# Emission of the PE warm-up filler matmuls in a list-scheduled two-layer hybrid mixer and MoE kernel

A Trainium2 kernel in Tile, reviewed for correctness before it was run.

## The reference

~~~python
import jax
import jax.numpy as jnp
from jax import lax
import numpy as np
D_MODEL = 1024
BATCH = 1
SEQ = 1024
DEPTH = 2
D_MIX = D_MODEL
GROUP_WIDTH = D_MIX // 4
MLA_V_DIM = 64
MLA_HEADS = GROUP_WIDTH // MLA_V_DIM
MLA_NOPE_DIM = 64
MLA_ROPE_DIM = 32
MLA_QK_DIM = MLA_NOPE_DIM + MLA_ROPE_DIM
MLA_Q_LORA = 3 * D_MODEL // 16
MLA_KV_LORA = D_MODEL // 8
ROPE_THETA = 10000.0
ATTN_BLOCK = 128
POOL_WINDOWS = (2, 4, 8, 16)
POOL_GROUP = GROUP_WIDTH // len(POOL_WINDOWS)
HGRN_DK = 64
HGRN_DV = 64
HGRN_HEADS = GROUP_WIDTH // HGRN_DV
HGRN_CHUNK = 128
CONV_CH = GROUP_WIDTH
CONV_K = 31
N_EXPERT_GROUPS = 4
EXPERTS_PER_GROUP = 8
N_EXPERTS = N_EXPERT_GROUPS * EXPERTS_PER_GROUP
TOP_K = 2
D_EXPERT = D_MODEL // 2
MOE_BLOCK = 128
EPS = 1e-6
IN_SIZES = (MLA_Q_LORA, MLA_KV_LORA, MLA_ROPE_DIM, GROUP_WIDTH,
            HGRN_HEADS * HGRN_DK, HGRN_HEADS * HGRN_DK, HGRN_HEADS * HGRN_DV, HGRN_HEADS * HGRN_DV,
            2 * CONV_CH)
IN_COLS = sum(IN_SIZES)
IN_OFFSETS = tuple(int(v) for v in np.cumsum(IN_SIZES)[:-1])
kernel_name = 'hybrid_parallel_heads_hmoe'
def rms_norm(x, g):
    xf = x.astype(jnp.float32)
    y = xf * lax.rsqrt(jnp.mean(xf * xf, axis=-1, keepdims=True) + EPS)
    return (y * g.astype(jnp.float32)).astype(x.dtype)
def layer_norm(x, g, b):
    xf = x.astype(jnp.float32)
    mu = jnp.mean(xf, axis=-1, keepdims=True)
    var = jnp.mean(jnp.square(xf - mu), axis=-1, keepdims=True)
    y = (xf - mu) * lax.rsqrt(var + EPS)
    return (y * g.astype(jnp.float32) + b.astype(jnp.float32)).astype(x.dtype)
def rope_tables(positions):
    half = MLA_ROPE_DIM // 2
    inv_freq = ROPE_THETA ** (-jnp.arange(half, dtype=jnp.float32) / half)
    ang = positions.astype(jnp.float32)[..., None] * inv_freq
    return jnp.cos(ang)[:, :, None, :], jnp.sin(ang)[:, :, None, :]
def apply_rope(x, cos, sin):
    x1, x2 = jnp.split(x, 2, axis=-1)
    cos = cos.astype(x.dtype)
    sin = sin.astype(x.dtype)
    return jnp.concatenate([x1 * cos - x2 * sin, x1 * sin + x2 * cos], axis=-1)
def causal_attention(q, k, v):
    B, S, H, Dq = q.shape
    nb = S // ATTN_BLOCK
    qb = q.reshape(B, nb, ATTN_BLOCK, H, Dq).transpose(1, 0, 2, 3, 4)
    starts = jnp.arange(nb, dtype=jnp.int32) * ATTN_BLOCK
    kpos = jnp.arange(S, dtype=jnp.int32)
    scale = MLA_QK_DIM ** -0.5
    def block(args):
        qi, st = args
        s = jnp.einsum('bqhd,bkhd->bhqk', qi, k).astype(jnp.float32) * scale
        qpos = st + jnp.arange(ATTN_BLOCK, dtype=jnp.int32)
        s = jnp.where(kpos[None, :] <= qpos[:, None], s, -1e30)
        p = jax.nn.softmax(s, axis=-1).astype(v.dtype)
        return jnp.einsum('bhqk,bkhd->bqhd', p, v)
    o = lax.map(block, (qb, starts))
    return o.transpose(1, 0, 2, 3, 4).reshape(B, S, H, v.shape[-1])
def mla_mixer(cq, ckv, krope, cos, sin, q_a_g, w_uq, kv_a_g, w_ukv, q_g, k_g):
    B, S, _ = cq.shape
    q = (rms_norm(cq, q_a_g) @ w_uq).reshape(B, S, MLA_HEADS, MLA_QK_DIM)
    kv = (rms_norm(ckv, kv_a_g) @ w_ukv).reshape(B, S, MLA_HEADS, MLA_NOPE_DIM + MLA_V_DIM)
    k_nope, v = jnp.split(kv, [MLA_NOPE_DIM], axis=-1)
    k_rope = jnp.broadcast_to(krope[:, :, None, :], (B, S, MLA_HEADS, MLA_ROPE_DIM))
    k = jnp.concatenate([k_nope, k_rope], axis=-1)
    q = rms_norm(q, q_g)
    k = rms_norm(k, k_g)
    q = jnp.concatenate([q[..., :MLA_NOPE_DIM], apply_rope(q[..., MLA_NOPE_DIM:], cos, sin)], axis=-1)
    k = jnp.concatenate([k[..., :MLA_NOPE_DIM], apply_rope(k[..., MLA_NOPE_DIM:], cos, sin)], axis=-1)
    o = causal_attention(q, k, v)
    return o.reshape(B, S, MLA_HEADS * MLA_V_DIM)
def pool_mixer(u, w_pool, scale):
    B, S, _ = u.shape
    uf = u.astype(jnp.float32).reshape(B, S, len(POOL_WINDOWS), POOL_GROUP)
    cs = jnp.cumsum(uf, axis=1)
    t1 = jnp.arange(1, S + 1, dtype=jnp.float32)
    outs = []
    for gi, w in enumerate(POOL_WINDOWS):
        csg = cs[:, :, gi]
        lag = jnp.pad(csg, ((0, 0), (w, 0), (0, 0)))[:, :S]
        mean = (csg - lag) / jnp.minimum(t1, w)[None, :, None]
        outs.append(mean - uf[:, :, gi])
    pooled = jnp.stack(outs, axis=2).astype(u.dtype)
    y = jnp.einsum('bsgc,gcd->bsgd', pooled, w_pool)
    return y.reshape(B, S, GROUP_WIDTH) * scale
def gated_recurrence_chunked(q, k, v, logf):
    B, S, H, DK = q.shape
    DV = v.shape[-1]
    nc = S // HGRN_CHUNK
    def to_chunks(a):
        return a.reshape(B, nc, HGRN_CHUNK, H, a.shape[-1]).transpose(1, 0, 3, 2, 4)
    causal = jnp.tril(jnp.ones((HGRN_CHUNK, HGRN_CHUNK), dtype=bool))
    def step(state, inp):
        qc, kc, vc, lc = inp
        b = jnp.cumsum(lc, axis=2)
        o_inter = jnp.einsum('bhtd,bhdv->bhtv', qc * jnp.exp(b), state)
        diff = b[:, :, :, None, :] - b[:, :, None, :, :]
        decay = jnp.exp(jnp.where(causal[:, :, None], diff, -jnp.inf))
        a = jnp.einsum('bhtd,bhtsd,bhsd->bhts', qc, decay, kc)
        o_intra = jnp.einsum('bhts,bhsv->bhtv', a, vc)
        b_last = b[:, :, -1:, :]
        new_state = jnp.exp(b_last[:, :, 0, :])[..., None] * state + \
            jnp.einsum('bhsd,bhsv->bhdv', kc * jnp.exp(b_last - b), vc)
        return new_state, o_inter + o_intra
    state0 = jnp.zeros((B, H, DK, DV), jnp.float32)
    _, o = lax.scan(step, state0, (to_chunks(q), to_chunks(k), to_chunks(v), to_chunks(logf)))
    return o.transpose(1, 0, 3, 2, 4).reshape(B, S, H, DV)
def hgrn2_mixer(hq, hf, hi, hg, lb, out_g):
    B, S, _ = hq.shape
    q = jax.nn.silu(hq.astype(jnp.float32)).reshape(B, S, HGRN_HEADS, HGRN_DK)
    zf = hf.astype(jnp.float32).reshape(B, S, HGRN_HEADS, HGRN_DK)
    lbh = lb.reshape(HGRN_HEADS, HGRN_DK)
    logf = jnp.logaddexp(jnp.log(lbh), jnp.log1p(-lbh) + jax.nn.log_sigmoid(zf))
    k = -jnp.expm1(logf)
    v = hi.astype(jnp.float32).reshape(B, S, HGRN_HEADS, HGRN_DV)
    o = gated_recurrence_chunked(q, k, v, logf)
    g = hg.astype(jnp.float32).reshape(B, S, HGRN_HEADS, HGRN_DV)
    o = rms_norm(o, out_g) * jax.nn.silu(g)
    return o.reshape(B, S, GROUP_WIDTH).astype(hq.dtype)
def conformer_conv_mixer(u2, dw_w, dw_b, ln_g, ln_b):
    a, gate = jnp.split(u2, 2, axis=-1)
    u = a * jax.nn.sigmoid(gate)
    u = lax.conv_general_dilated(
        u, dw_w[:, None, :].astype(u.dtype), window_strides=(1,), padding=[(CONV_K - 1, 0)],
        dimension_numbers=('NWC', 'WIO', 'NWC'), feature_group_count=CONV_CH) + dw_b
    u = layer_norm(u, ln_g, ln_b)
    return jax.nn.silu(u)
def token_mixer(h, cos, sin, lb, w_in, q_a_g, w_uq, kv_a_g, w_ukv, q_g, k_g, w_pool, pool_scale,
                hgrn_out_g, dw_w, dw_b, ln_g, ln_b, w_out):
    z = h @ w_in
    cq, ckv, krope, u_pool, hq, hf, hi, hg, u_conv = jnp.split(z, list(IN_OFFSETS), axis=-1)
    y_mla = mla_mixer(cq, ckv, krope, cos, sin, q_a_g, w_uq, kv_a_g, w_ukv, q_g, k_g)
    y_pool = pool_mixer(u_pool, w_pool, pool_scale)
    y_hgrn = hgrn2_mixer(hq, hf, hi, hg, lb, hgrn_out_g)
    y_conv = conformer_conv_mixer(u_conv, dw_w, dw_b, ln_g, ln_b)
    y = jnp.concatenate([y_mla, y_pool, y_hgrn, y_conv], axis=-1)
    return y @ w_out
def hierarchical_moe(h, rg_w, rg_b, re_w, re_b, w1, w3, w2):
    B, S, D = h.shape
    N = B * S
    xf = h.reshape(N, D)
    g_logits = (xf @ rg_w).astype(jnp.float32) + rg_b
    g_prob = jax.nn.softmax(g_logits, axis=-1)
    g_idx = jnp.argmax(g_logits, axis=-1).astype(jnp.int32)
    g_w = jnp.take_along_axis(g_prob, g_idx[:, None], axis=-1)
    e_logits = ((xf @ re_w).astype(jnp.float32) + re_b).reshape(N, N_EXPERT_GROUPS, EXPERTS_PER_GROUP)
    e_logits = jnp.take_along_axis(e_logits, g_idx[:, None, None], axis=1)[:, 0]
    top_l, top_i = lax.top_k(e_logits, TOP_K)
    e_w = jax.nn.softmax(top_l, axis=-1) * g_w
    expert_id = (g_idx[:, None] * EXPERTS_PER_GROUP + top_i).reshape(-1).astype(jnp.int32)
    weight = e_w.reshape(-1)
    token = jnp.repeat(jnp.arange(N, dtype=jnp.int32), TOP_K)
    A = N * TOP_K
    order = jnp.argsort(expert_id)
    e_sorted = expert_id[order]
    tok_sorted = token[order]
    w_sorted = weight[order]
    counts = jax.ops.segment_sum(jnp.ones((A,), jnp.int32), expert_id, num_segments=N_EXPERTS)
    start = jnp.cumsum(counts) - counts
    padded = (counts + MOE_BLOCK - 1) // MOE_BLOCK * MOE_BLOCK
    padded_end = jnp.cumsum(padded)
    padded_start = padded_end - padded
    dest = padded_start[e_sorted] + jnp.arange(A, dtype=jnp.int32) - start[e_sorted]
    n_rows = (-(-A // MOE_BLOCK) + N_EXPERTS) * MOE_BLOCK
    n_blocks = n_rows // MOE_BLOCK
    row_tok = jnp.full((n_rows,), N, jnp.int32).at[dest].set(tok_sorted)
    row_w = jnp.zeros((n_rows,), jnp.float32).at[dest].set(w_sorted)
    blk_start = jnp.arange(n_blocks, dtype=jnp.int32) * MOE_BLOCK
    blk_expert = jnp.minimum(jnp.searchsorted(padded_end, blk_start, side='right'), N_EXPERTS - 1)
    x_pad = jnp.concatenate([xf, jnp.zeros((1, D), xf.dtype)], axis=0)
    def run_block(args):
        toks, wts, e = args
        xb = x_pad[toks]
        hb = jax.nn.silu(xb @ w1[e]) * (xb @ w3[e])
        return (hb @ w2[e]) * wts[:, None].astype(xb.dtype)
    yb = lax.map(run_block, (row_tok.reshape(n_blocks, MOE_BLOCK), row_w.reshape(n_blocks, MOE_BLOCK), blk_expert))
    y = jnp.zeros((N + 1, D), h.dtype).at[row_tok].add(yb.reshape(n_rows, D).astype(h.dtype))
    return y[:N].reshape(B, S, D)
def setup_inputs(seed: int = 0) -> dict:
    key = jax.random.key(seed)
    ks = jax.random.split(key, 32)
    f32 = jnp.float32
    L, D = DEPTH, D_MODEL
    def nrm(k, shape, scale):
        return jax.random.normal(k, shape, f32) * scale
    def gain(k, shape):
        return 1.0 + 0.02 * jax.random.normal(k, shape, f32)
    return {
        'x': nrm(ks[0], (BATCH, SEQ, D), 1.0),
        'c': nrm(ks[1], (BATCH, D), 1.0),
        'positions': jnp.arange(SEQ, dtype=jnp.int32)[None, :] + jax.random.randint(ks[2], (BATCH, 1), 0, 4096, dtype=jnp.int32),
        'w_ada': nrm(ks[3], (L, D, 6 * D), 0.5 * D ** -0.5),
        'b_ada': nrm(ks[4], (L, 6 * D), 0.02),
        'norm1_g': gain(ks[5], (L, D)),
        'norm2_g': gain(ks[6], (L, D)),
        'w_in': nrm(ks[7], (L, D, IN_COLS), D ** -0.5),
        'q_a_norm_g': gain(ks[8], (L, MLA_Q_LORA)),
        'w_uq': nrm(ks[9], (L, MLA_Q_LORA, MLA_HEADS * MLA_QK_DIM), MLA_Q_LORA ** -0.5),
        'kv_a_norm_g': gain(ks[10], (L, MLA_KV_LORA)),
        'w_ukv': nrm(ks[11], (L, MLA_KV_LORA, MLA_HEADS * (MLA_NOPE_DIM + MLA_V_DIM)), MLA_KV_LORA ** -0.5),
        'q_norm_g': gain(ks[12], (L, MLA_QK_DIM)),
        'k_norm_g': gain(ks[13], (L, MLA_QK_DIM)),
        'w_pool': nrm(ks[14], (L, len(POOL_WINDOWS), POOL_GROUP, POOL_GROUP), POOL_GROUP ** -0.5),
        'pool_scale': 1.0 + 0.1 * jax.random.normal(ks[15], (L, GROUP_WIDTH), f32),
        'hgrn_lb_logits': nrm(ks[16], (DEPTH, HGRN_HEADS * HGRN_DK), 1.0),
        'hgrn_out_norm_g': gain(ks[17], (L, HGRN_DV)),
        'conv_dw_w': nrm(ks[18], (L, CONV_K, CONV_CH), CONV_K ** -0.5),
        'conv_dw_b': nrm(ks[19], (L, CONV_CH), 0.02),
        'conv_ln_g': gain(ks[20], (L, CONV_CH)),
        'conv_ln_b': nrm(ks[21], (L, CONV_CH), 0.02),
        'w_out': nrm(ks[22], (L, D_MIX, D), D_MIX ** -0.5),
        'router_group_w': nrm(ks[23], (L, D, N_EXPERT_GROUPS), D ** -0.5),
        'router_group_b': nrm(ks[24], (L, N_EXPERT_GROUPS), 0.01),
        'router_expert_w': nrm(ks[25], (L, D, N_EXPERTS), D ** -0.5),
        'router_expert_b': nrm(ks[26], (L, N_EXPERTS), 0.01),
        'w1': nrm(ks[27], (L, N_EXPERTS, D, D_EXPERT), D ** -0.5),
        'w3': nrm(ks[28], (L, N_EXPERTS, D, D_EXPERT), D ** -0.5),
        'w2': nrm(ks[29], (L, N_EXPERTS, D_EXPERT, D), D_EXPERT ** -0.5),
    }
def reference(x, c, positions, w_ada, b_ada, norm1_g, norm2_g, w_in, q_a_norm_g, w_uq, kv_a_norm_g, w_ukv,
              q_norm_g, k_norm_g, w_pool, pool_scale, hgrn_lb_logits, hgrn_out_norm_g, conv_dw_w, conv_dw_b,
              conv_ln_g, conv_ln_b, w_out, router_group_w, router_group_b, router_expert_w, router_expert_b,
              w1, w3, w2):
    cos, sin = rope_tables(positions)
    lb_cum = jnp.cumsum(jax.nn.softmax(hgrn_lb_logits.astype(jnp.float32), axis=0), axis=0)
    lower_bounds = lb_cum - lb_cum[0:1]
    c_act = jax.nn.silu(c)
    for l in range(DEPTH):
        mod = (c_act @ w_ada[l] + b_ada[l])[:, None, :]
        sh1, sc1, g1, sh2, sc2, g2 = jnp.split(mod, 6, axis=-1)
        h = rms_norm(x, norm1_g[l]) * (1 + sc1) + sh1
        x = x + g1 * token_mixer(h, cos, sin, lower_bounds[l], w_in[l], q_a_norm_g[l], w_uq[l], kv_a_norm_g[l],
                                 w_ukv[l], q_norm_g[l], k_norm_g[l], w_pool[l], pool_scale[l], hgrn_out_norm_g[l],
                                 conv_dw_w[l], conv_dw_b[l], conv_ln_g[l], conv_ln_b[l], w_out[l])
        h = rms_norm(x, norm2_g[l]) * (1 + sc2) + sh2
        x = x + g2 * hierarchical_moe(h, router_group_w[l], router_group_b[l], router_expert_w[l],
                                      router_expert_b[l], w1[l], w3[l], w2[l])
    return x
_drawn_inputs = setup_inputs
def setup_inputs(seed=0):
    import zlib
    import numpy as np
    out = dict(_drawn_inputs(seed))
    spreads = {}
    factors = {'norm1_g': 5.495,
     'norm2_g': 3.164,
     'q_a_norm_g': 8.0,
     'kv_a_norm_g': 8.0,
     'q_norm_g': 8.0,
     'k_norm_g': 8.0,
     'hgrn_lb_logits': 3.436,
     'hgrn_out_norm_g': 8.0,
     'conv_dw_b': 6.476,
     'conv_ln_g': 27.343,
     'conv_ln_b': 25.124,
     'router_group_b': 8.0,
     'router_expert_b': 6.909}
    for name, (base, spread) in spreads.items():
        noise = np.random.default_rng([zlib.crc32(name.encode()), seed]).standard_normal(out[name].shape)
        drawn = base * np.exp(spread * noise) if base else spread * noise
        out[name] = jnp.asarray(drawn.astype(out[name].dtype))
    for name, factor in factors.items():
        out[name] = (out[name] * factor).astype(out[name].dtype)
    return out
~~~

## The kernel before

This version read memory that it had not written, or went out of bounds:

~~~text
RuntimeError: Attempt to read data for sbuf tensor identb_2_283 (id: 59) accessed memory that's uninitialized
~~~

Parts that the change does not touch are left out, as marked.

~~~python
import bisect
import collections
import contextlib
import functools
import heapq
import math
import random
from collections import deque
from contextlib import ExitStack
import numpy as np
import concourse.bass as bass
import concourse.tile as tile
from concourse import bass_utils, mybir
from concourse.masks import make_identity
from concourse.tensor_handle import PSumTensorHandle, SBTensorHandle
from concourse._compat import with_exitstack
F32 = mybir.dt.float32
F32R = mybir.dt.float32r
BF16 = mybir.dt.bfloat16
I32 = mybir.dt.int32
U32 = mybir.dt.uint32
U8 = mybir.dt.uint8
AF = mybir.ActivationFunctionType
ALU = mybir.AluOpType
AX = mybir.AxisListType
PSUM = bass.MemoryType.PSUM
DRAM = bass.MemoryType.DRAM
P = 128
S = 1024
D = 1024
L = 2
NT = S // P
KT = D // P
NE = 32
FE = 512
EPS = 1e-6
NEG = -1e30
HALF = 512
TPH = HALF // P
LEVELS = (128, 64, 32, 16, 8, 4, 2)
BIG = float(1 << 20)
MAXOVER = 16
NSLOT = 39
NRING = 7
NHP = 2
NMM = 5
LANES = 4
QK_SPARE = 4
WO_SPARE = 4
RES0 = 14
RES = 10
SPLIT_AHEAD = 3
H2 = "ACT"
NFIRST = 2
NWFIRST = 1
NAHEAD = 4
ADA = {
# ... lines 58 to 60 left out
IDLE = 0.5
LAG = ({}, {})
QK_GATE = (("conv", 1), ("yhgrn", 1))
IN_ORD = ("hq conv hv mla pool", "conv hq hv mla pool")
AHEAD = 3500.0
ROUNDS = 6
REBINDS = 20
SEEDS = (0, 0, 0)
NOISE = 500.0
SLOTS = {"slot": tuple(f"s{n}" for n in range(30)), "long": tuple(f"l{n}" for n in range(16)), "bank": tuple(f"b{n}" for n in range(7))}
LOOP = True
TABLES = {AF.Exp: "exp", AF.Ln: "ln", AF.Silu: "silu", AF.Sigmoid: "sigmoid", AF.Sin: "sin"}
ENGINES = ("PE", "Activation", "DVE", "Pool", "SP")
LATENCY = {
# ... lines 75 to 79 left out
TABLE_LOAD = 1283.0
TABLE_SLACK = 1300.0
DMA_RATE = 360.0
ROWS_USED = 0.5
DMA_ISSUE = {"SP": 475.0, "Pool": 1038.0}
DMA_START = {"SP": 1100.0, "Pool": 2140.0}
DMA_DONE = 960.0
PE_TICK = 10240.0 / 3
PE_BUSY = 3340
PE_WARM = 4400
WARM_LEAD = 400.0
FILL = 216.0
PE_FORCE = 3700
FILL_RATE = 2.37
NEXT = mybir.DependencyInfo(mybir.DependencyClass.NoSync, mybir.DependencyReason.DATA)
AFTER = mybir.DependencyInfo(mybir.DependencyClass.Sync, mybir.DependencyReason.SCHED_ONLY)
class Op:
    def __init__(self, engine, method, args, kw):
        self.engine, self.method, self.args, self.kw = engine, method, args, kw
        self.outs, self.ins = [], []
        first = "out" not in kw
        for a in args:
            if isinstance(a, bass.AP):
                (self.outs if first else self.ins).append(a)
                first = False
        for n, a in kw.items():
            if isinstance(a, bass.IndirectOffsetOnAxis):
                self.ins.append(a.ap)
            elif isinstance(a, bass.AP):
                (self.outs if n in ("out", "accum_out") else self.ins).append(a)
        self.dma = "dma" in method
        self.in_order = False
        self.operands = [(a, False) for a in self.ins] + [(a, True) for a in self.outs]
@functools.lru_cache(maxsize=None)
def bits(offset, size, pattern):
# ... lines 115 to 127 left out
SIZE = {F32: 4, F32R: 4, I32: 4, U32: 4, BF16: 2, U8: 1}
# ... lines 129 to 141 left out
def dependences(I, turn_of):
    seen, holder, last_turn, before, out, pe = {}, {}, {}, {}, [], {}
    for n, op in enumerate(I):
        D = set()
        R = [(ap.tensor.name, region(ap), w) for ap, w in op.operands if not ap.tensor.name.startswith("in_")]
# ... lines 147 to 178 left out
def duration(op):
    e = op.engine
    out, src, method = op.outs[0], op.ins, op.method
    N = max(a.free_size() for a in (*src, out))
    if e == "Activation":
        more = len(op.outs) - 1 + sum(s.free_size() == 1 for s in src[1:])
        return 0.833 * N + (51.5 if str(src[0].space) == bass.MemoryType.PSUM else 94) + 93 * more
    if e == "DVE":
# ... lines 187 to 191 left out
        wide = [s for s in src if s.free_size() >= max(2, N // 2)]
        fast = not any(str(s.space) == bass.MemoryType.PSUM for s in (*wide, out)) and len(wide) < 2 and (method == "tensor_copy" or scalar)
        if method == "tensor_copy" and wide and str(wide[0].space) != bass.MemoryType.PSUM:
            fast = True
# ... lines 196 to 205 left out
def pe_duration(op):
    w, mv = op.ins
    N, M, K = op.outs[0].free_size(), w.free_size(), w.ap[0][1]
# ... lines 209 to 220 left out
def shares_port(op):
# ... lines 222 to 226 left out
    if len(chip) > 1:
        return True
    near = all(str(a.space) != bass.MemoryType.PSUM for a in (*op.ins, *op.outs))
    return near and bool(chip) and op.method in ("tensor_copy", "tensor_scalar")
class Schedule:
    def __init__(self, I, turn_of, in_order, shared):
# ... lines 233 to 237 left out
        self.uses = {}
        for k, op in enumerate(I):
            for name in dict.fromkeys(ap.tensor.name for ap, _ in op.operands):
                if name in shared:
# ... lines 242 to 247 left out
        last = {}
        for k, op in enumerate(I):
            if self.dma[k]:
                if not op.in_order:
                    continue
                q = "load"
            elif in_order[k]:
                q = self.E[k]
            else:
                continue
            if q in last:
                if last[q] not in self.D[k]:
# ... lines 260 to 262 left out
        self.dur, self.transfer, self.pe = [0.0] * n, [0.0] * n, {}
        for k, op in enumerate(I):
            e = self.E[k]
            if self.dma[k]:
# ... lines 267 to 276 left out
        self.port = [shares_port(op) for op in I]
        self.table = [TABLES.get(op.args[2]) if op.method == "activation" else None for op in I]
        self.share(())
    def delay(self, i, k):
# ... lines 281 to 298 left out
    def bind(self, got, slots, kinds_of, resident, kept):
# ... lines 300 to 320 left out
        for a, name, b in sorted(times):
            if name in resident:
                continue
            kinds = [q for q in kinds_of[name] if free[q]]
            if not kinds:
# ... lines 326 to 343 left out
    def critical(self):
        key = [0.0] * self.n
        for k in range(self.n - 1, -1, -1):
            b = max((key[s] + t for s, t, _ in self.after[k]), default=0.0)
            key[k] = b + self.dur[k] + ((DMA_START["SP"] + self.transfer[k]) if self.dma[k] else 0.0)
        return key
    def pick(self, waiting, ready, free, limit):
        best = None
        for r in ENGINES:
# ... lines 353 to 356 left out
            else:
                continue
            s = max(s, limit.get(r, 0.0))
            if best is None or s < best[0]:
                best = (s, r)
        return best
    def forward(self, key):
# ... lines 364 to 373 left out
        columns = collections.defaultdict(float)
        table, fillers = None, []
        port = 0.0
        for _ in range(n):
            s, r = self.pick(waiting, ready, free, {"SP": queue - AHEAD}) or (0.0, None)
            if r is None:
                return None
            W, A = waiting[r], ready[r]
            while W and W[0][0] <= s:
                k = heapq.heappop(W)[1]
                heapq.heappush(A, (-key[k], k))
            k = heapq.heappop(A)[1]
            d = dur[k]
            if r == "Activation":
                f = self.table[k]
                if f not in (None, table) and table is not None:
                    skipped, other = [], None
                    while A and len(skipped) < 12 and key[k] + A[0][0] < TABLE_SLACK:
                        x = heapq.heappop(A)
                        if self.table[x[1]] in (None, table):
                            other = x[1]
                            break
                        skipped.append(x)
                    for x in skipped:
                        heapq.heappush(A, x)
                    if other is not None:
                        heapq.heappush(A, (-key[k], k))
                        k, d, f = other, dur[other], self.table[other]
                if f not in (None, table):
                    d += TABLE_LOAD
                    table = f
            if r == "SP" and s > max(free[r], at[k]) + 20:
                held.append(k)
            s = max(s, at[k])
            if r == "PE":
                d, load, one, cols = self.pe[k]
                while fillers is not None and order[r]:
                    t = pe_end
                    tick, part = divmod(t, PE_TICK)
                    slow = 1 + (columns[int(tick) - 1] < PE_BUSY)
                    if t + FILL * slow > s:
                        least = columns[int(tick)] + (PE_TICK - part - FILL) * FILL_RATE
                        if slow > 1 or least > PE_FORCE or t + 2 * FILL < s:
                            break
                        s = t + FILL
                        fillers.append(t)
                        pe_end, last_pass = s, FILL
                        columns[int(pe_end // PE_TICK)] += 512
                        continue
                    if columns[int(tick)] >= PE_WARM * (part + WARM_LEAD) / PE_TICK:
                        pe_end, last_pass = t + FILL, 0.0
                        continue
                    fillers.append(t)
                    pe_end, last_pass = t + FILL * slow, FILL
                    columns[int(pe_end // PE_TICK)] += 512
                x = max(0.0, load - (s - pe_end) - last_pass) if s < pe_end + load else 0.0
                if columns[int(s // PE_TICK) - 1] < PE_BUSY:
                    d, x = d * 2, x * 2
                s += x
                last_pass, pe_end = one, s + d
                columns[int(pe_end // PE_TICK)] += cols
            if self.port[k]:
                s = max(s, port)
                port = s + d
            start[k] = s
            end = free[r] = s + d
            order[r].append(k)
            if self.dma[k]:
                x = max(s + DMA_START[r], queue)
                end = queue = x + self.transfer[k]
                span[k] = (x, end)
            for q, t, chained in self.after[k]:
                at[q] = max(at[q], s if chained else end + t)
                left[q] -= 1
                if not left[q]:
                    heapq.heappush(waiting[self.E[q]], (at[q], q))
        return max(*free.values(), queue), order, start, held, span, fillers
    def backward(self, key):
        n, dur = self.n, self.dur
        left = [len(a) for a in self.after]
        at, fin = [0.0] * n, [0.0] * n
        waiting, ready = {r: [] for r in ENGINES}, {r: [] for r in ENGINES}
        free = dict.fromkeys(ENGINES, 0.0)
        queue = port = 0.0
        for k in range(n):
            if not left[k]:
                heapq.heappush(waiting[self.E[k]], (0.0, k))
        for _ in range(n):
            s, r = self.pick(waiting, ready, free, {}) or (0.0, None)
            if r is None:
                return None
            W, A = waiting[r], ready[r]
            while W and W[0][0] <= s:
                k = heapq.heappop(W)[1]
                heapq.heappush(A, (-key[k], k))
            k = heapq.heappop(A)[1]
            s = max(s, at[k])
            if self.port[k]:
                s = max(s, port)
                port = s + dur[k]
            if self.dma[k]:
                queue = max(at[k], queue) + self.transfer[k]
                issued = free[r] + dur[k]
                e = max(queue + DMA_START[r], issued)
                free[r] = issued if issued > e - 600 else e
            else:
                e = free[r] = s + dur[k]
            fin[k] = e
            for q, t, chained in self.before[k]:
                at[q] = max(at[q], 0.0 if chained else e + t)
                left[q] -= 1
                if not left[q]:
                    heapq.heappush(waiting[self.E[q]], (at[q], q))
        return fin
def solve(S, first, slots, kinds_of, resident, kept, seed):
    rnd = random.Random(seed)
    S.share(first)
    key, got = S.critical(), None
    for _ in range(ROUNDS):
        g = S.forward(key)
        key = S.backward(g[2])
        if got is None or g[0] < got[0]:
            got = g
    best = None
    for _ in range(REBINDS):
        bound = S.bind(got, slots, kinds_of, resident, kept)
        if bound is None:
            got = best[0]
            continue
        where, lines = bound
        S.share(lines)
        start, here = got[2], None
        for _ in range(3):
            key = S.backward(start)
            g = key and S.forward([k + rnd.uniform(-NOISE, NOISE) for k in key])
            if g is None:
                break
            start = g[2]
            if here is None or g[0] < here[0]:
                here = g
        if here is None:
            got = best[0]
            continue
        got = here
        if best is None or got[0] < best[0][0]:
            best = got, where
        elif got[0] > 1.02 * best[0][0]:
            got = best[0]
    return best
class Engine:
    def __init__(self, program, name, real):
        self.program, self.name, self.real = program, name, real
    def __getattr__(self, method):
        def call(*args, **kw):
            args = [a if isinstance(a, bass.AP) or not hasattr(a, "ap") or not callable(a.ap) else a.ap() for a in args]
            op = Op(self.name, method, args, kw)
            if self.program.direct:
                return self.program.make(op)
            op.in_order = self.program.in_order
            self.program.ops.append(op)
        return call
class Program:
    def __init__(self, tc):
        self.tc, self.nc = tc, tc.nc
        self.vector, self.scalar, self.gpsimd = (Engine(self, n, e) for n, e in (("DVE", tc.nc.vector), ("Activation", tc.nc.scalar), ("Pool", tc.nc.gpsimd)))
        self.tensor, self.sync = Engine(self, "PE", tc.nc.tensor), Engine(self, "SP", tc.nc.sync)
        self.engines = {e.name: e.real for e in (self.vector, self.scalar, self.gpsimd, self.tensor, self.sync)}
        self.direct = self.in_order = False
        self.ops = []
        self.made_of = {}
        self.real = {}
        self.views = {}
    @contextlib.contextmanager
    def ordered(self):
        self.in_order = True
        yield
        self.in_order = False
    def tile(self, name, shape, dt, space, make):
        handle = (PSumTensorHandle if space == PSUM else SBTensorHandle)(name, shape, dt)
        self.made_of[name] = make
        return handle.ap()
    def true(self, x):
        if isinstance(x, bass.IndirectOffsetOnAxis):
            return bass.IndirectOffsetOnAxis(ap=self.true(x.ap), axis=x.axis)
        if not isinstance(x, bass.AP) or x.tensor.name not in self.made_of:
            return x
        name = x.tensor.name
        if name not in self.real:
            self.real[name] = self.made_of[name](name)
        if (name, x.dtype) not in self.views:
            a = self.real[name]
            self.views[name, x.dtype] = (a if x.dtype == a.dtype else a.bitcast(x.dtype)).tensor
        return bass.AP(self.views[name, x.dtype], x.offset, x.ap)
    def make(self, op):
        f = getattr(self.engines[op.engine], op.method)
        return f(*(self.true(a) for a in op.args), **{n: self.true(a) for n, a in op.kw.items()})
    def emit(self, I, got, filler):
        _, order, start, held, span, fillers = got
        made = {}
        I, start, order = list(I), list(start), dict(order)
        for t in fillers:
            order["PE"] = order["PE"] + [len(I)]
            I.append(filler)
            start.append(t)
        order["PE"] = sorted(order["PE"], key=lambda k: start[k])
        with self.nc.allow_non_contiguous_dma(reason="small weights by channel"):
            for k in sorted(range(len(I)), key=lambda k: (start[k], k)):
                self.make(I[k])
                made[k] = self.nc.cur_bb.bb.instructions[-1]
        for l in order.values():
            for a, b in zip(l, l[1:]):
                self.tc.add_manual_dep(made[b], made[a].name, NEXT, reason="order")
        done = sorted((x[1], k) for k, x in enumerate(span) if x)
        for k in held:
            j = bisect.bisect_right(done, (start[k] - DMA_DONE + 80, len(I))) - 1
            if j >= 0 and start[done[j][1]] < start[k]:
                self.tc.add_manual_dep(made[k], made[done[j][1]].name, AFTER, reason="queue")
@with_exitstack
def hybrid_parallel_heads_hmoe(ctx: ExitStack, tc: tile.TileContext, d, out):
    nc = Program(tc)
    counter = [0]
    turn_of, turns = {}, {}
    def new(pool, shape, dt, tag, bufs=None):
        counter[0] += 1
        kw = {} if bufs is None else {"bufs": bufs}
        name = f"{tag}_{counter[0]}"
        n = turns.get((id(pool), tag), 0)
        turns[id(pool), tag] = n + 1
        turn_of[name] = (id(pool), tag, n % (bufs or 1))
        return nc.tile(name, shape, dt, None, lambda name: pool.tile(shape, dt, tag=tag, name=name, **kw))
    cp = ctx.enter_context(tc.tile_pool(name="const", bufs=1, side="left"))
    dp = ctx.enter_context(tc.tile_pool(name="dram", bufs=1, space=DRAM))
    pp = ctx.enter_context(tc.tile_pool(name="psum", bufs=1, space=PSUM))
    smp = ctx.enter_context(tc.tile_pool(name="small", bufs=1, side="left"))
    ap = ctx.enter_context(tc.tile_pool(name="arena", bufs=1, side="right", reuse_waits="tile"))
    def ctile(shape, dt, tag):
        return new(cp, shape, dt, tag)
    class Clock:
        PER = {"DVE": 1.05, "Activation": 0.84, "Pool": 2.2}
        def __init__(self):
            self.seen = 0
            self.last = 0.0
            self.floor = 0.0
            self.busy = {}
            self.access = {}
            self.free_at = {}
            self.before = {}
        def cost(self, op):
            e = op.engine
            out = op.outs[0]
            n = out.free_size()
            if op.dma:
                return min(out.nbytes(), op.ins[0].nbytes()) / 358.0, 2100.0
            if e == "PE":
                return max(25.0, n / 2.4 * ((2 if op.method == "transpose" else 4) if op.ins[1].dtype == F32 else 1)), 170.0
            n = max([n] + [a.free_size() for a in op.ins])
            per = self.PER.get(e, 1.0)
            if e == "Pool" and op.method in ("memset", "tensor_copy"):
                per = 1.0
            if e == "Pool" and op.kw.get("op") == ALU.pow:
                per = 165.0
            return n * per + 65, 180.0
        def place(self, op, t0):
            e = op.engine
            dur, lat = self.cost(op)
            start = self.floor
            marks = []
            for w, l in ((True, op.outs), (False, op.ins)):
                for ap in l:
                    name = ap.tensor.name
                    if str(ap.space) == bass.MemoryType.DRAM and name.startswith("in_"):
                        continue
                    p = ap.ap[0][0]
                    lo = ap.offset % p if p and str(ap.space) != bass.MemoryType.DRAM else ap.offset
                    hi = lo + 1 + sum(s * (c - 1) for s, c in (ap.ap[1:] if str(ap.space) != bass.MemoryType.DRAM else ap.ap))
                    start = max(start, self.before.get(name, 0.0))
                    for a, b, end, wr in self.access.get(name, ()):
                        if (w or wr) and a < hi and lo < b:
                            start = max(start, end)
                    marks.append((name, lo, hi, w))
            if op.dma:
                e = "DMA"
            B = self.busy.setdefault(e, [])
            at = len(B)
            i = bisect.bisect_left(B, (start, 0.0))
            if i and B[i - 1][1] > start:
                start = B[i - 1][1]
            while i < len(B) and B[i][0] < start + dur:
                start = max(start, B[i][1])
                i += 1
            B.insert(i, (start, start + dur))
            end = start + dur + lat
            for name, lo, hi, w in marks:
                l = self.access.setdefault(name, [])
                if w and len(l) > 8:
                    l[:] = [x for x in l if not (lo <= x[0] and x[1] <= hi and x[2] <= end)]
                l.append((lo, hi, end, w))
                g = slot_of.get(name, turn_of.get(name))
                if g is not None:
                    self.free_at[g] = max(self.free_at.get(g, 0.0), end)
            return end if e != "DMA" else t0
        def advance(self):
            for op in nc.ops[self.seen :]:
                self.last = self.place(op, self.last)
            self.seen = len(nc.ops)
    clock = Clock()
    slot_of = {}
    kinds_of = {}
    freed = set()
    where = {}
    spare = {}
    class Arena:
        def __init__(self, prefix, n, space):
            self.line = deque(f"{prefix}{i}" for i in range(n))
            self.held = {}
            self.space = space
        def __call__(self, shape, dt=F32, name="t"):
            counter[0] += 1
            name = f"{name}_{counter[0]}"
            size = int(np.prod(shape[1:])) * SIZE[dt]
            pool = pp if self.space == PSUM else ap
            kinds_of[name] = ("bank",) if self.space == PSUM else ("slot", "long") if size <= 4096 else ("long",)
            if nc.direct:
                s = where[name] = next(spare[q] for q in kinds_of[name] if spare[q]).popleft()
                tag = None
            else:
                clock.advance()
                tag = slot_of[name] = self.line.popleft()
                clock.before[name] = clock.free_at.get(tag, 0.0)
            t = nc.tile(name, shape, dt, self.space, lambda name: pool.tile(shape, dt, tag=where[name], name=name, bufs=1))
            self.held[name] = tag
            return t
        def free(self, *tiles):
            for t in tiles:
                name = t.tensor.name
                tag = self.held.pop(name)
                if nc.direct:
                    spare[next(q for q, l in SLOTS.items() if where[name] in l)].append(where[name])
                else:
                    freed.add(name)
                    self.line.append(tag)
    mm = qp = Arena("mm", NMM, PSUM)
    hp = Arena("hp", NHP, PSUM)
    def bank(cls):
        return cls([P, 512], F32, "ps")
    def until(cond):
        first = True
        while not cond():
            yield first
            first = None
    def need(*pairs):
        yield from until(lambda: all(len(a.line) >= n for a, n in pairs))
    def weave(streams):
        clock.advance()
        base = clock.last
        live = [[t * 1e3 + base, n, g] for n, (t, g) in enumerate(streams)]
        stuck = set()
        def key(s):
            return (s[0] + 1e3 * LAG[part[0] % 2].get(s[2].gi_code.co_name, 0.0), s[1])
        while live:
            ready = [s for s in live if s[1] not in stuck]
            assert ready, "no stream can go on"
            s = min(ready, key=key)
            now = clock.last = s[0]
            try:
                cost = next(s[2])
            except StopIteration:
                live.remove(s)
                stuck.clear()
                clock.advance()
                continue
            if cost is None or cost is True:
                if cost:
                    stuck.clear()
                    clock.advance()
                    s[0] = clock.last
                stuck.add(s[1])
                continue
            clock.advance()
            s[0] = clock.last
            if s[0] == now:
                s[0] += cost * 1e3 * IDLE
            for o in live:
                if o[1] in stuck:
                    o[0] = max(o[0], now)
            stuck.clear()
    in_order = []
    resident = {}
    part = [0]
    def written():
        return len(nc.ops)
    def begin_part():
        clock.advance()
        clock.floor = clock.last = max((b[-1][1] for b in clock.busy.values()), default=0.0)
        nc.ops.clear()
        clock.seen = 0
    def end_part():
        clock.advance()
        I = list(nc.ops)
        S = Schedule(I, turn_of, [any(a <= k < b for a, b in in_order) for k in range(len(I))], slot_of)
        in_order.clear()
        lines = collections.defaultdict(list)
# ... lines 776 to 798 left out
    warm = nc.tile("warm", [P, 512], F32, PSUM, lambda name: pp.tile([P, 512], F32, tag=name, name=name, bufs=1))
# ... lines 800 to 848 left out
    nc.vector.tensor_copy(cmaskt, tm5)
    for i, B in enumerate(LEVELS):
        h = B // 2
        tm4 = temp([P, 64], F32)
# ... lines 853 to 932 left out
    xd = [dp.tile([S, D], F32, tag=f"xd{l}", name=f"xd{l}") for l in range(L)]
    hd = [dp.tile([S, D], F32, tag=f"hd{l}", name=f"hd{l}") for l in range(L)]
    yd = [dp.tile([2 * S, D], F32, tag=f"yd{l}", name=f"yd{l}") for l in range(L)]
    md = [dp.tile([4, D], F32, tag=f"md{l}", name=f"md{l}") for l in range(L)]
    ysp = {n: [dp.tile([2, P, 2, HALF], F32, tag=f"y{n}{l}", name=f"y{n}{l}") for l in range(L)] for n in ("pool", "hgrn", "conv")}
    td = [dp.tile([P, 256], I32, tag=f"td{l}", name=f"td{l}") for l in range(L)]
    ts_ = [dp.tile([P, 256], I32, tag=f"ts{l}", name=f"ts{l}") for l in range(L)]
# ... lines 940 to 1060 left out
    def small_weights(l):
# ... lines 1062 to 1084 left out
        nc.sync.dma_start(w["n2"], d["norm2_g"][l].rearrange("(k p) -> p k", p=P))
        for j, n in enumerate(("conv_dw_b", "conv_ln_g", "conv_ln_b")):
            nc.sync.dma_start(w["cv"][:, j, :], d[n][l].rearrange("(b p) -> p b", p=P))
        nc.sync.dma_start(w["psc"], d["pool_scale"][l].rearrange("(b p) -> p b", p=P))
# ... lines 1089 to 1092 left out
        nc.sync.dma_start(w["ga"][:, 2:3], d["kv_a_norm_g"][l].rearrange("(p o) -> p o", o=1))
        for j, n in enumerate(("q_norm_g", "k_norm_g")):
            nc.sync.dma_start(w["gc"][0:64, j : j + 1], d[n][l, 0:64].rearrange("(p o) -> p o", o=1))
        nc.sync.dma_start(w["rw"][:, :, 0:4], d["router_group_w"][l].rearrange("(k p) g -> p k g", p=P))
        nc.sync.dma_start(w["rw"][:, :, 4:36], d["router_expert_w"][l].rearrange("(k p) g -> p k g", p=P))
        for j, n in enumerate(("q_norm_g", "k_norm_g")):
            nc.gpsimd.dma_start(w["gr"][:, j, :], d[n][l, 64:96].partition_broadcast(P))
        nc.gpsimd.memset(w["wp"], 0.0)
# ... lines 1101 to 1106 left out
    COLS = {"hq": (608, 512), "hv": (1120, 512), "conv": (1632, 512), "mla": (0, 352), "pool": (352, 256)}
    IN_ORDER = tuple(tuple((n, *COLS[n]) for n in o.split()) for o in IN_ORD)
# ... lines 1109 to 1147 left out
    def front(l, sw, ws, xs0, ew):
# ... lines 1149 to 1159 left out
        def norm(hf):
            yield from need((sa, 10))
            hT[hf] = [(sa([P, 2, HALF], F32R, "hTH"), sa([P, 2, HALF], F32R, "hTL")) for _ in range(KT // 2)]
            for t2 in range(TPH // 2):
                yield from need((sa, 1))
                F = sa([P, 4, 256], name="hf")
# ... lines 1166 to 1201 left out
        def chunk(hf, c0, C, feature, evac):
            n = (C // P) if feature else TPH
            W = HALF if feature else C
# ... lines 1205 to 1251 left out
        def mla_in(hf):
# ... lines 1253 to 1258 left out
            def evac(j, ps):
                i = hf * TPH + j
                z = st["z", i // 2][:, i % 2, :]
                nc.scalar.activation(z, ps[:, :352], AF.Copy)
                for a, (lo, hi) in enumerate(((0, 192), (192, 320), (320, 352))):
                    nc.scalar.activation(jk[:, : hi - lo], z[:, lo:hi], AF.Square, accum_out=st["ss"][:, i * 3 + a : i * 3 + a + 1])
            yield from chunk(hf, 0, 352, False, evac)
# ... lines 1266 to 1346 left out
        def pool_mix():
            yield from until(lambda: ("pool", 1) in done)
            N = S + 15
            for b in range(2):
# ... lines 1351 to 1355 left out
                for w in ((2, 4) if b == 0 else (2, 4, 8, 16)):
# ... lines 1357 to 1360 left out
                    for r in range(2):
                        if w != 2 ** (1 + 2 * b + r):
                            continue
                        sl = slice(64 * r, 64 * r + 64)
                        nc.vector.scalar_tensor_tensor(m[sl, :], a[sl, 15:], poolw[sl, b : b + 1], pu[b][sl, 16:], op0=ALU.mult, op1=ALU.subtract)
# ... lines 1366 to 1383 left out
        def hgrn(hf):
# ... lines 1385 to 1412 left out
            AT = [sa([P, 2, 2, 2, P], name="hAT") for _ in range(2)]
            Q = [sa([P, 2, TPH, 2, 64], name="hQ") for _ in range(2)]
            for a in (*AT, *Q):
                nc.gpsimd.memset(a, 0.0)
            def level(lv, B):
                h = B // 2
                X = sa([P, 2, HALF], name="hX")
# ... lines 1420 to 1434 left out
            def gram(lv, B, X):
                h = B // 2
                for cp in range(2):
                    G = bank(hp)
# ... lines 1439 to 1485 left out
            X = level(0, LEVELS[0])
            for lv, B in enumerate(LEVELS):
# ... lines 1488 to 1493 left out
                X = nxt
# ... lines 1495 to 1564 left out
        QK = {}
        vt = {}
        at = {}
        def prepare():
# ... lines 1569 to 1576 left out
            for w, g in ((wq[:, 0, :], ga[:, 0:1]), (wq[64:, 1, :], ga[64:, 1:2]), (wk, ga[:, 2:3])):
                nc.scalar.activation(w, w, AF.Copy, scale=g)
            for n, tb in enumerate((tq, tk)):
                for j, (t, o) in enumerate(((cos, 0), (sin, 16), (sin, 0), (cos, 16))):
                    nc.gpsimd.tensor_tensor(tb[:, j], t, sw["gr"][:, n, o : o + 16].unsqueeze(1).to_broadcast([P, NT, 16]), op=ALU.mult)
            at.update(wq=wq, wk=wk, wt=wt, tq=tq, tk=tk)
# ... lines 1583 to 1615 left out
        def qkv(i):
# ... lines 1617 to 1637 left out
            ps = bank(qp)
            for a, lo in enumerate((0, 64, 192)):
                nc.tensor.transpose(ps[:, a * P : (a + 1) * P], z[:, lo : lo + P], ident)
            nc.scalar.activation(ct, ps[:, :384], AF.Copy)
# ... lines 1642 to 1670 left out
            x1, x2 = qk[:, 0:4, 64:80], qk[:, 0:4, 80:96]
            for j, x in enumerate((x1, x2, x1, x2)):
                nc.gpsimd.tensor_tensor(rt[:, j], x, tq[:, j, i, :].unsqueeze(1).to_broadcast([P, 4, 16]), op=ALU.mult)
            nc.gpsimd.tensor_tensor(x1, rt[:, 0], rt[:, 1], op=ALU.subtract)
# ... lines 1675 to 1807 left out
        def project(hf):
# ... lines 1809 to 1819 left out
            for n in ("mla", "pool", "hgrn", "conv"):
                if n == "mla":
                    yy.append(y["mla", hf])
                    continue
                yield from need((sa, 3))
                H, Lo = sa([P, 2, HALF], F32R, "yH"), sa([P, 2, HALF], F32R, "yL")
# ... lines 1826 to 1911 left out
        def route(i, x):
# ... lines 1913 to 1983 left out
            E = new(smp, [P, 2, 32], F32, "E", 2)
# ... lines 1985 to 2018 left out
            W = sa([P, 1024], F32R, name="onehot")
# ... lines 2020 to 2071 left out
        K = sa([1, 1024], name="over")
# ... lines 2073 to 2087 left out
    PARTS = 12
# ... lines 2089 to 2185 left out
    TASKS = [("x", 0)] + [("u", 0, i) for i in range(2)]
# ... lines 2187 to 2189 left out
    TASKS = [t for t in TASKS if t[1] < NE]
    SPLITS = [(t[1], t[2] if t[0] == "u" else 8 + t[2]) for t in TASKS if t[0] in "ud"]
    ORDER = [(e_, part_of(i)) for e_, i in SPLITS]
# ... lines 2193 to 2197 left out
    def experts(l, ew, gidx, sidx, ovi):
# ... lines 2199 to 2209 left out
        def overflow(xg):
            n = tc.nc.values_load(nc.true(ovi[0:1, 16:17]), min_val=0, max_val=MAXOVER - 1)
            with tc.For_i(0, n, 1) as j:
# ... lines 2213 to 2220 left out
                def load(p, n=[0]):
                    raw = wblock(l, er, p, True)
                    n[0] += 1
                    if n[0] > 4:
                        tc.add_manual_dep(tc.nc.cur_bb.bb.instructions[-1], rows.name, AFTER, reason="queue")
# ... lines 2226 to 2288 left out
_INS = [
# ... lines 2290 to 2294 left out
_OUTS = [((1, 1024, 1024), "float32")]
def kernel(**inputs):
# ... lines 2297 to 2301 left out
    nc = _bacc.Bacc("TRN2", target_bir_lowering=False, num_devices=1)
    arrays, args = {}, {}
    for name in _INS:
        a = _np.ascontiguousarray(inputs[name])
# ... lines 2306 to 2308 left out
        args[name] = nc.dram_tensor(f"in_{name}_dram", a.shape, _mybir.dt.from_np(a.dtype), kind="ExternalInput").ap()
    outs = []
    for i, (shape, dtype) in enumerate(_OUTS):
        dt = _mybir.dt.from_np(_np.dtype(dtype))
        outs.append(nc.dram_tensor(f"out_{i}_dram", shape, dt, kind="ExternalOutput").ap())
    with _tile.TileContext(nc, schedule_with_timeline_sim=True) as tc:
        hybrid_parallel_heads_hmoe(tc, args, outs[0])
    r = _run(nc, [arrays], core_ids=[0])
    got = tuple(r.results[0][f"out_{i}_dram"] for i in range(len(_OUTS)))
    return got[0]
~~~

## The change

The kernel records its operations part by part, orders them with its own timing model, and emits them to Tile in order of modelled start. Where the model sees the tensor engine idle, it inserts dummy matmuls into a spare PSUM bank so that the PE clock stays high. The change looks up when the operands of that dummy matmul are written within the part, and leaves out every filler whose modelled time is not after the last such write. In parts that do not write the operands, the fillers stay as they were.

~~~diff
--- before.py
+++ after.py
@@ -570,9 +570,13 @@
     def emit(self, I, got, filler):
         _, order, start, held, span, fillers = got
         made = {}
         I, start, order = list(I), list(start), dict(order)
+        read = {a.tensor.name for a in filler.args[1:]}
+        since = max((start[k] for k, op in enumerate(I) if any(a.tensor.name in read for a in op.outs)), default=0.0)
         for t in fillers:
+            if t <= since:
+                continue
             order["PE"] = order["PE"] + [len(I)]
             I.append(filler)
             start.append(t)
         order["PE"] = sorted(order["PE"], key=lambda k: start[k])
~~~

## The check

The check is the build for the chip, then a run in the instruction-level simulator with its race detector on. The run must end, and the outputs must be finite and agree with the reference within bounds. The ways it can end:

A. it passes
B. a data race: two accesses to the same memory (SBUF, PSUM or DRAM) that nothing orders, a PSUM bank conflict among them
C. a semaphore race: a wait that different increments can meet, or an increment or clear that is not ordered with a wait and can change what the wait sees
D. deadlock or hang: instructions wait on each other for ever, whether the build finds the cycle, the simulator stops, or the run times out
E. NaN or inf turns up in an output or on the way
F. wrong values: finite, but they differ from the reference by more than the check allows
G. a read of memory that was never written or still holds another tile's data, or an access out of bounds
H. the build refuses the kernel: no space, an operand or instruction that the hardware rules do not allow, or a check of the builder such as low-precision accumulation
I. the chip stops the program with an error

## The review, before the run

**The fault being repaired.** A filler is not in `I` when `Schedule` is built, so `dependences` never links it to the writer of its operands. `forward` records only times in `fillers`. `emit` creates instructions in the order `sorted(range(len(I)), key=lambda k: (start[k], k))`. A filler earlier than the write of `identb_2` is therefore traced before it. Tile sees no earlier write, so it adds no wait, and the simulator reads NaN-filled SBUF. This fits the message. If only fillers use that tile, its write has almost no critical-path weight and may be placed late.

**Does the filter catch every early filler?** `since` is the maximum start over all ops whose `outs` name a tensor in `read`. A tile written in several pieces is thus covered by its last piece. A surviving filler has `t > since`, so it sorts strictly after every writer. Tile then records the RAW dependence and supplies the PE wait. The modelled time need not be exact, because only trace order matters.

**Do the names match?** `read` takes `a.tensor.name` from recorded APs, and the `outs` are recorded APs too. Both carry the symbolic handle name, before `true()` substitutes the real tile. A broadcast or sliced view keeps the name. `Op.__init__` puts the first positional AP in `outs`, so memset and tensor_copy writers are seen. `args[1:]` skips the output `warm`.

**Are the writers in the same part's list?** This deserves the least trust, because the line that writes `identb` is among those left out. If it were emitted directly, or never, `since` would be 0.0 and only fillers at `t <= 0` would go. A direct write before the part would not have given the old error. A total absence of a write is unlikely for a named identity constant. The tensor id 59 on something created second by counter also suggests lazy creation during scheduled emission.

**Later parts.** No op writes `identb`, so `default=0.0` applies. The tile is in the `bufs=1` const pool and has been written by the first part. At most a filler at time zero is lost.

**Index bookkeeping.** The `continue` comes before all three appends, so `order["PE"]`, `I` and `start` stay aligned. `since` is computed before any filler is appended. `held` and `span` refer only to original indices. `made` is filled for every emitted index, so the `NEXT` chain has no missing key.

**Deadlock.** Emission and PE order both follow start time. On a tie, the stable sort and the larger index both put the filler last. Every edge, including the new RAW wait, points to an earlier-traced instruction. Slots and banks are bound before emission, and dropping fillers does not change them.

**PSUM.** `SLOTS["bank"]` holds seven banks and `warm` takes the eighth, so 8 of 8 are used. The Trainium skill's PSUM page says a first matmul clears written bits over its own bank and quadrants. No real accumulation group shares the `warm` bank, so none is disturbed. Consecutive fillers overwrite `warm` on one engine, and no line shown reads it.

**Races.** The `identb` write and the filler read are both seen by Tile, with the write traced first, so a semaphore orders them. No synchronisation edge between real ops is removed. The `NEXT` links are rebuilt over the shorter list.

**Numerics.** Fillers do not feed any result. Fewer fillers can leave the PE clock cold for longer, which costs time only.

**Build.** The earlier version reached the simulator's memory check. This version emits the same instructions or fewer, with no new operand form.

**Remaining risk.** The old run stopped early, so a later fault in unchanged code could have been hidden. Nothing in the visible code points to one.

Chances: A 82%, B 3%, C 1%, D 2%, E 1%, F 5%, G 5%, H 1%, I 0%.

Forecast: A.

## The result

The version passed the check. It also gave the right result on a Trainium2 chip.

## Why

**The one edit.** The version before stopped on a read of `identb_2_283` that nothing had written. The version after differs only in `emit` and passes. The edit adds no instruction; it only leaves some fillers out. So the bad read belonged to an omitted filler or depended on one. The filler's definition is left out above, so its use of `identb` is inferred from the message and from `read = {a.tensor.name for a in filler.args[1:]}`.

**What orders the operand.** Fillers are times appended in `forward`, after `Schedule` has built its dependences, so no edge ties them to the writer of their operands. Instructions are traced in the order `sorted(range(len(I)), key=lambda k: (start[k], k))`, and Tile derives read-after-write waits from that order.

A filler traced before the writer gets no such wait. The later write would instead have to wait for the filler's read, so the early read is certain rather than a matter of timing. Now `if t <= since: continue` drops every such filler. A survivor has `t > since`, sorts behind every writer in the part, and gets its wait from Tile even if the model's times are wrong.

**Why the last write counts.** `since` is a `max` over all ops whose `outs` touch the operand. If a tile is written in pieces, a `min` would let fillers in between the pieces, traced ahead of a needed write. Whether `identb` is written in pieces is not shown.

**Why the names match.** Both the filler's arguments and `op.outs` hold the symbolic handles from `Program.tile`; for a recorded operation `true` swaps in the real tiles when `make` emits it. Comparing with the names of real tiles could have matched nothing, left `since` at `0.0` and kept nearly all the early fillers (not run).

**Indices.** The `continue` stands before the three lines that extend `order["PE"]`, `I` and `start`. Placed after the first of them, it would put an index into `order["PE"]` with no instruction of its own at that point, and either the sort by `start[k]` would run past its list or one index would stand more than once in the PE order (not run). `span` and `held` keep their meaning because the original indices do not move.

**No cycle.** PE order and trace order both follow `start`, so the new wait points at an earlier-traced instruction, as do the `NEXT` edges. The `AFTER` edges made in `emit` demand `start[done[j][1]] < start[k]`.

**PSUM.** `SLOTS["bank"]` names seven banks and `warm`, at `[P, 512]` of `F32`, fills one more, which makes eight. A filler therefore clears no written-bits of a real accumulation group. That layout is the same in both versions.

**Later parts.** Where no op writes the operand, `default=0.0` removes at most a filler at time zero. The operand must then already hold its data from an earlier part; the pass agrees with this, but the lines that write `identb` are left out.

**Not settled.** No message names the instruction that made the bad read. How many fillers were dropped, and what that costs in PE clock, is not shown.

## On a chip

A simulator pass does not show whether the remaining fillers keep the PE clock up, because by the Trainium skill's TensorE page that depends on a free-running activity window; the chip run settles only that the result is right, and no time is shown. What the old early filler would have done on a chip is not run; by the description of the change its output goes to a spare PSUM bank, and no printed line reads `warm`.

## The review in hindsight

The forecast was right, and the deciding step was "A surviving filler has `t > since`, so it sorts strictly after every writer", joined to the remark that only trace order matters and not the accuracy of the modelled time. The check that both sides use symbolic names closed one way for the filter to do nothing.

One support was weak: "The tensor id 59 on something created second by counter also suggests lazy creation during scheduled emission." Lazy creation follows directly from `true`, which makes the real tile at first use; the id proves nothing about where the write is emitted. The stronger argument for a write inside the part was at hand in the same paragraph: a direct write before the part would have been traced first, and the old read would not have failed.

## What to carry to other kernels

When a pass inserts instructions after the dependences have been computed, check each inserted operand against the place where its writer is traced, because Tile derives a read-after-write wait from writes it has already seen. Where a filter goes by modelled time, check that trace order is sorted by that same time, that the bound is the last write of the operand, and that a part without such a write follows one that made it. Check too that names are compared at one level, symbolic or real, and that a skipped entry leaves parallel lists aligned.
